# A change to a kernel

A Trainium2 kernel in Tile. Each change is traced through the code before it is run; then its result is given, and at the end why.

## The inputs

From the reference program:

~~~python
D_MODEL = 2048
BATCH = 1
SEQ = 256
DEPTH = 1
N_MEM = 256
LRU_WIDTH = D_MODEL
LRU_BLOCKS = 16
LRU_BLOCK_DIM = LRU_WIDTH // LRU_BLOCKS
CONV_WIDTH = 4
LRU_C = 8.0
HEAD_DIM = 128
N_Q_HEADS = 16
N_KV_HEADS = 4
Q_GROUP = N_Q_HEADS // N_KV_HEADS
WINDOW = 128
BLOCK = 128
N_X_HEADS = 4
X_HEAD_DIM = D_MODEL // N_X_HEADS
D_FF = 4 * D_MODEL
N_BRANCH = 3
ROPE_THETA = 10000.0
EPS = 1e-6
SPLITS = (LRU_WIDTH, LRU_WIDTH, N_Q_HEADS * HEAD_DIM, N_KV_HEADS * HEAD_DIM,
          N_KV_HEADS * HEAD_DIM, N_X_HEADS * X_HEAD_DIM, N_BRANCH * D_MODEL)
kernel_name = 'hybrid_rglru_swa_memxattn_block'
~~~

The reference program's inputs, by name, type and shape:

~~~text
x: float32 [1, 256, 2048]
mem: float32 [1, 256, 2048]
positions: int32 [1, 256]
norm_mix_pre: float32 [1, 2048]
norm_mix_post: float32 [1, 2048]
norm_mem: float32 [1, 2048]
w_in: float32 [1, 2048, 15360]
b_gate: float32 [1, 6144]
conv_w: float32 [1, 4, 2048]
conv_b: float32 [1, 2048]
wr_f: float32 [1, 16, 128, 128]
br_f: float32 [1, 16, 128]
wi_f: float32 [1, 16, 128, 128]
bi_f: float32 [1, 16, 128]
lam_f: float32 [1, 2048]
wr_b: float32 [1, 16, 128, 128]
br_b: float32 [1, 16, 128]
wi_b: float32 [1, 16, 128, 128]
bi_b: float32 [1, 16, 128]
lam_b: float32 [1, 2048]
attn_sink: float32 [1, 16]
w_mem_kv: float32 [1, 2048, 4096]
w_br_lru: float32 [1, 2048, 2048]
w_br_attn: float32 [1, 2048, 2048]
w_br_mem: float32 [1, 2048, 2048]
w_out: float32 [1, 2048, 2048]
norm_mlp_pre: float32 [1, 2048]
norm_mlp_post: float32 [1, 2048]
w_up: float32 [1, 2048, 8192]
w_down: float32 [1, 8192, 2048]
~~~

## The kernel

This version passes the check below. Parts that the changes do not touch are left out, as marked.

~~~python
from collections import deque
from contextlib import ExitStack
import concourse.bass as bass
import concourse.tile as tile
from concourse import mybir
from concourse.masks import make_identity
F32 = mybir.dt.float32
F32R = mybir.dt.float32r
BF16 = mybir.dt.bfloat16
I32 = mybir.dt.int32
AF = mybir.ActivationFunctionType
ALU = mybir.AluOpType
AX = mybir.AxisListType
P = 128
S = 256
D = 2048
KT = D // P
HALF = KT * P // 2
NFF = 4
NCH = 344
NPAGE = 29
EPS = 1e-6
MAGIC = 12582912.0
INV_2PI_NUM = 15915494309189533576888376337251436203445964574046
INV_2PI_DEN = 10 ** 50
TWO_PI = 6.2831850051879883
VEC = {}
def _vec_layout():
    at = 0
    for name, n in (
        ("norm_mix_pre", 16), ("norm_mix_post", 16), ("norm_mem", 16), ("norm_mlp_pre", 16),
        ("norm_mlp_post", 16), ("b_gate", 48), ("conv_w", 64), ("conv_b", 16), ("br_f", 16),
        ("bi_f", 16), ("br_b", 16), ("bi_b", 16), ("lam_f", 16), ("lam_b", 16),
    ):
        VEC[name] = at
        at += n
    return at
NVEC = _vec_layout()
def _pieces(bits, count):
    from fractions import Fraction
    rest = Fraction(INV_2PI_NUM, INV_2PI_DEN)
    out = []
    for _ in range(count):
        e = 0
        while abs(rest) * Fraction(2) ** e < 1:
            e += 1
        scale = Fraction(2) ** (e + bits - 1)
        c = Fraction(round(rest * scale)) / scale
        out.append(float(c))
        rest -= c
    return out
class Body:
    def __init__(self, tc, ctx, io):
        self.tc, self.nc, self.io = tc, tc.nc, io
        ec = ctx.enter_context
        self.const = ec(tc.tile_pool(name="const", bufs=1))
        self.wraw = ec(tc.tile_pool(name="wraw", bufs=5))
        self.wsp = ec(tc.tile_pool(name="wsp", bufs=4))
        self.pages = ec(tc.tile_pool(name="pages", bufs=NPAGE))
        self.tmp = ec(tc.tile_pool(name="tmp", bufs=6))
        self.small = ec(tc.tile_pool(name="small", bufs=6))
        self.pmm = ec(tc.tile_pool(name="pmm", bufs=4, space=bass.MemoryType.PSUM))
        self.psc = ec(tc.tile_pool(name="psc", bufs=2, space=bass.MemoryType.PSUM))
        self.ptp = ec(tc.tile_pool(name="ptp", bufs=1, space=bass.MemoryType.PSUM))
        self.pav = ec(tc.tile_pool(name="pav", bufs=1, space=bass.MemoryType.PSUM))
        self.plan = []
        self.held = {}
        self.bg = deque()
    def page_fp(self, name):
        return self.pages.tile([P, 4, S], F32, tag="pg", name=name)
    def page_act(self, name):
        return self.pages.tile([P, 2, 2 * S], F32R, tag="pg", name=name)
    def act(self, name):
        return [None] * 8, name
    def t1(self, name="t1", bufs=None):
        return self.tmp.tile([P, S], F32, tag="t1", name=name)
    def pump(self, n=1):
        for _ in range(n):
            if self.bg:
                self.bg.popleft()()
    def flush(self):
        while self.bg:
            self.bg.popleft()()
    def part(self, src, hi, lo):
        nc = self.nc
        raw = self.wraw.tile([P, HALF], F32, tag="raw", name="raw")
        nc.sync.dma_start(raw, src)
        nc.scalar.activation(hi, raw, AF.Copy)
        nc.vector.tensor_tensor(lo, raw, hi.bitcast(F32), op=ALU.subtract)
    def emit(self, c, h):
        if c >= NCH or (c, h) in self.held:
            return
        wh = self.wsp.tile([P, HALF], F32R, tag="wh", name="wh")
        wl = self.wsp.tile([P, HALF], F32R, tag="wl", name="wl")
        self.part(self.io["wall"][c][:, h * HALF:(h + 1) * HALF], wh, wl)
        self.held[c, h] = (wh, wl)
    def ahead(self):
        for h in range(2):
            self.emit(len(self.plan), h)
    def chunk(self, spec):
        c = len(self.plan)
        self.plan.append(spec)
        for h in range(2):
            self.emit(c, h)
        return [self.held.pop((c, h)) for h in range(2)]
    def mm(self, ps, w, act, k):
        nc = self.nc
        wh, wl = (x[:, (k % 8) * P:(k % 8 + 1) * P] for x in w[k // 8])
        a = act[k // 2][:, k % 2, :]
        if k == KT - 1:
            nc.tensor.matmul(ps[:, S:], wl, a[:, :S], start=False, stop=False)
            nc.tensor.matmul(ps, wh, a, start=False, stop=True)
        else:
            nc.tensor.matmul(ps, wh, a, start=(k == 0), stop=False)
            nc.tensor.matmul(ps[:, S:], wl, a[:, :S], start=False, stop=False)
    def proj(self, act, spec):
        w = self.chunk(spec)
        ps = self.pmm.tile([P, 2 * S], F32, tag="mm", name="ps")
        for k in range(KT):
            self.mm(ps, w, act, k)
        self.ahead()
        return ps
    def proj2(self, act, specs):
        c = len(self.plan)
        for h in range(2):
            for i in range(2):
                self.emit(c + i, h)
        w = [self.chunk(s) for s in specs]
        ps = [self.pmm.tile([P, 2 * S], F32, tag="mm", name="ps") for _ in range(2)]
        for k in range(KT):
            for i in range(2):
                self.mm(ps[i], w[i], act, k)
        self.ahead()
        return ps
    def proj_one(self, act, spec):
        nc = self.nc
        w = self.chunk(spec)
        ps = self.pmm.tile([P, 2 * S], F32, tag="mm", name="ps")
        o = ps[:, :S]
        for k in range(KT):
            wh, wl = (x[:, (k % 8) * P:(k % 8 + 1) * P] for x in w[k // 8])
            a = act[k // 2][:, k % 2, :]
            nc.tensor.matmul(o, wh, a[:, :S], start=(k == 0), stop=False)
            nc.tensor.matmul(o, wh, a[:, S:], start=False, stop=False)
            nc.tensor.matmul(o, wl, a[:, :S], start=False, stop=(k == KT - 1))
        self.ahead()
        return o
    def proj_tok(self, act, specs, pump=2):
        nc = self.nc
        pst = [self.pmm.tile([P, 512], F32, tag="mm", name="pst") for _ in range(2)]
        for ci, spec in enumerate(specs):
            w = self.chunk(spec)
            for kk in range(4):
                k = ci * 4 + kk
                wh, wl = (x[:, (kk % 2) * 512:(kk % 2 + 1) * 512] for x in w[kk // 2])
                a = act[k // 2][:, k % 2, :]
                for t in range(2):
                    xh = a[:, t * P:(t + 1) * P]
                    xl = a[:, S + t * P:S + (t + 1) * P]
                    nc.tensor.matmul(pst[t], xh, wh, start=(k == 0), stop=False)
                    nc.tensor.matmul(pst[t], xh, wl, start=False, stop=False)
                    nc.tensor.matmul(pst[t], xl, wh, start=False, stop=(k == KT - 1))
            self.ahead()
            self.pump(pump)
        return pst
    def ysum(self, ps, out, r=None):
        t = self.t1("evac")
        self.nc.scalar.activation(t, ps[:, S:2 * S], AF.Copy)
        self.nc.vector.tensor_tensor(out, ps[:, :S], t, op=ALU.add)
        if r is not None:
            self.nc.gpsimd.tensor_tensor(out, out, r, op=ALU.mult)
    def split(self, src, hi, lo):
        self.nc.scalar.activation(hi, src, AF.Copy)
        self.nc.vector.tensor_tensor(lo, src, hi.bitcast(F32), op=ALU.subtract)
    def hl(self, act, t):
        a = act[t // 2]
        return a[:, t % 2, :S], a[:, t % 2, S:]
    def v(self, name, i):
        at = VEC[name] + i
        return self.vec[:, at:at + 1]
    def setup(self):
        nc, io = self.nc, self.io
        c = self.const
        self.vec = c.tile([P, NVEC], F32, name="vec")
        nc.sync.dma_start(self.vec, io["vec"])
        self.ones = c.tile([P, P], F32, name="ones")
        nc.gpsimd.memset(self.ones, 1.0)
        self.eps = c.tile([P, 1], F32, name="eps")
        nc.gpsimd.memset(self.eps, EPS)
        self.sink = c.tile([P, 16], F32, name="sink")
        self.nsink = c.tile([P, 16], F32, name="nsink")
        self.pos = c.tile([P, S], I32, name="pos")
        self.freq = c.tile([P, 1], F32, name="freq")
        self.cos2 = c.tile([P, 2, S], F32, name="cos2")
        self.sin2 = c.tile([P, 2, S], F32, name="sin2")
        self.rate = c.tile([P, 2, 32], F32, name="rate")
    def setup_rest(self):
        nc, io = self.nc, self.io
        c = self.const
        nc.sync.dma_start(self.sink, io["sink"])
        nc.sync.dma_start(self.pos, io["pos"])
        nc.sync.dma_start(self.freq, io["freq"])
        nc.vector.tensor_scalar(self.nsink, self.sink, -1.0, None, op0=ALU.mult)
        self.ident = c.tile([P, P], F32, name="ident")
        make_identity(nc, self.ident)
        self.identb = c.tile([P, P], BF16, name="identb")
        make_identity(nc, self.identb)
        self.masks = []
        for t in range(2):
            m = c.tile([P, P], BF16, name=f"mask{t}")
            nc.gpsimd.memset(m, 0.0)
            sgn = 1 if t == 0 else -1
            nc.gpsimd.affine_select(
                out=m, in_=m, compare_op=ALU.is_ge, fill=-1e30, base=0,
                pattern=[[-sgn, P]], channel_multiplier=sgn,
            )
            self.masks.append(m)
    def rates(self):
        nc = self.nc
        at = VEC["lam_f"]
        lam = self.vec[:, at:at + 32]
        def sm(name):
            return self.const.tile([P, 32], F32, name=name)
        nl, al, z, d, s, s2, p, q = (sm(f"rt_{i}") for i in range(8))
        nc.vector.tensor_scalar(nl, lam, -1.0, None, op0=ALU.mult)
        nc.vector.tensor_tensor(al, lam, nl, op=ALU.max)
        nc.scalar.activation(z, al, AF.Exp, scale=-1.0)
        nc.vector.tensor_scalar(d, z, 2.0, None, op0=ALU.add)
        nc.vector.reciprocal(d, d)
        nc.vector.tensor_tensor(s, z, d, op=ALU.mult)
        nc.vector.tensor_tensor(s2, s, s, op=ALU.mult)
        nc.vector.tensor_scalar(p, s2, 1.0 / 17, None, op0=ALU.mult)
        for k in range(7, 0, -1):
            nc.vector.scalar_tensor_tensor(p, p, 1.0 / (2 * k + 1), s2, op0=ALU.add, op1=ALU.mult)
        nc.vector.scalar_tensor_tensor(q, p, 1.0, s, op0=ALU.add, op1=ALU.mult)
        nc.vector.tensor_scalar(nl, nl, 0.0, None, op0=ALU.max)
        nc.vector.scalar_tensor_tensor(q, q, 2.0, nl, op0=ALU.mult, op1=ALU.add)
        nc.vector.tensor_scalar(self.rate[:, 0, :], q, 8.0, None, op0=ALU.mult)
        nc.vector.tensor_scalar(self.rate[:, 1, :], q, -8.0, None, op0=ALU.mult)
    def rotary(self):
        nc = self.nc
        V = nc.vector
        pg = self.page_fp("rot4")
        ang, lo, n, acc = (pg[:, i, :] for i in range(4))
        hi = self.page_act("roth")[:, 0, :S]
        V.tensor_copy(ang, self.pos)
        V.tensor_scalar(ang, ang, self.freq[:, 0:1], None, op0=ALU.mult)
        V.tensor_copy(hi, ang)
        V.tensor_tensor(lo, ang, hi.bitcast(F32), op=ALU.subtract)
        hif = hi.bitcast(F32)
        c = _pieces(12, 5)
        first = True
        for src, whole, direct in ((hif, c[:3], c[3:]), (lo, c[:2], c[2:4])):
            for x in whole:
                V.tensor_scalar(n, src, x, MAGIC, op0=ALU.mult, op1=ALU.add)
                V.tensor_scalar(n, n, -MAGIC, None, op0=ALU.add)
                if first:
                    V.scalar_tensor_tensor(acc, src, x, n, op0=ALU.mult, op1=ALU.subtract)
                    first = False
                else:
                    V.scalar_tensor_tensor(n, src, x, n, op0=ALU.mult, op1=ALU.subtract)
                    V.tensor_tensor(acc, acc, n, op=ALU.add)
            for x in direct:
                V.scalar_tensor_tensor(acc, src, x, acc, op0=ALU.mult, op1=ALU.add)
        for out, shift in ((self.sin2, 0.0), (self.cos2, 0.25)):
            if shift:
                V.tensor_scalar(acc, acc, shift, None, op0=ALU.add)
            V.tensor_scalar(n, acc, MAGIC, None, op0=ALU.add)
            V.tensor_scalar(n, n, -MAGIC, None, op0=ALU.add)
            V.tensor_tensor(acc, acc, n, op=ALU.subtract)
            nc.scalar.activation(n, acc, AF.Sin, scale=TWO_PI)
            for i in range(2):
                V.tensor_tensor(out[:, i, :], n, self.rx, op=ALU.mult)
    def rstd(self, ps_half, name, bufs=1):
        nc = self.nc
        r = self.tmp.tile([P, S], F32, tag=name, name=name, bufs=bufs)
        nc.scalar.activation(r, ps_half, AF.Sqrt, scale=1.0 / D, bias=self.eps[:, 0:1])
        nc.vector.reciprocal(r, r)
        return r
    def bsum(self, *accs):
        ps = self.psc.tile([P, 2 * S], F32, tag="sc", name="bs")
        for i, a in enumerate(accs):
            self.nc.tensor.matmul(ps[:, :S], self.ones, a, start=(i == 0), stop=(i == len(accs) - 1))
        return ps[:, :S]
    def pair_sq(self, eng, accs, key, y):
        if key not in accs:
            pg = self.page_fp("sq" + key)
            accs[key], accs[key, "t"] = pg[:, 0:2, :], pg[:, 2:4, :]
            eng.tensor_tensor(accs[key], y, y, op=ALU.mult)
        else:
            sq, t = accs[key], accs[key, "t"]
            eng.tensor_tensor(t, y, y, op=ALU.mult)
            eng.tensor_tensor(sq, sq, t, op=ALU.add)
    def square_into(self, acc, y, first):
        nc = self.nc
        if first:
            nc.gpsimd.tensor_tensor(acc, y, y, op=ALU.mult)
        else:
            t = self.t1("sqr")
            nc.gpsimd.tensor_tensor(t, y, y, op=ALU.mult)
            nc.gpsimd.tensor_tensor(acc, acc, t, op=ALU.add)
    def scaled_split(self, src, gcol, hi, lo):
        self.nc.scalar.activation(hi, src, AF.Identity, scale=gcol)
        self.nc.vector.scalar_tensor_tensor(lo, src, gcol, hi.bitcast(F32), op0=ALU.mult, op1=ALU.subtract)
    def by_token(self, r, name):
        nc = self.nc
        col = self.const.tile([P, 2], F32, name=name)
        for t in range(2):
            ps = self.psc.tile([P, 2 * S], F32, tag="sc", name="rt")
            nc.tensor.transpose(ps[:, :P], r[:, t * P:(t + 1) * P], self.ident)
            nc.vector.tensor_copy(col[:, t:t + 1], ps[:, 0:1])
        return col
    def first_act(self):
        nc = self.nc
        hm, accs = [], {}
        pages = [self.page_fp("xp") for _ in range(4)]
        for i in range(8):
            xp = pages[i // 2][:, 2 * (i % 2):2 * (i % 2) + 2, :]
            nc.sync.dma_start(xp, self.io["xT"][:, 2 * i:2 * i + 2, :])
            if i in (0, 1):
                self.emit(i, 0)
            hm.append(self.page_act("hm"))
            for j in range(2):
                self.scaled_split(xp[:, j, :], self.v("norm_mix_pre", 2 * i + j), *self.hl(hm, 2 * i + j))
        for c in range(2):
            self.emit(c, 1)
        for i in range(8):
            xp = pages[i // 2][:, 2 * (i % 2):2 * (i % 2) + 2, :]
            if i < 4:
                self.pair_sq(nc.gpsimd, accs, "p", xp)
            else:
                self.pair_sq(nc.vector, accs, "d", xp)
        self.accs = accs
        return hm
    def pair_rstd(self, accs, name):
        p, d = accs["p"], accs["d"]
        return self.rstd(self.bsum(p[:, 0, :], p[:, 1, :], d[:, 0, :], d[:, 1, :]), name)
    def mem_tasks(self, mn):
        nc = self.nc
        accs, box = {}, {}
        def load(g):
            def go():
                box[g] = self.page_fp("mp")
                nc.sync.dma_start(box[g], self.io["memT"][:, 4 * g:4 * g + 4, :])
                for i in range(2):
                    self.pair_sq(nc.gpsimd, accs, "p", box[g][:, 2 * i:2 * i + 2, :])
            return go
        def norm(k):
            def go():
                if k % 2 == 0:
                    mn.append(self.page_act("mn"))
                self.scaled_split(box[k // 4][:, k % 4, :], self.v("norm_mem", k), *self.hl(mn, k))
            return go
        def stat():
            p = accs["p"]
            self.rm = self.rstd(self.bsum(p[:, 0, :], p[:, 1, :]), "rm")
            self.rmcol = self.by_token(self.rm, "rmcol")
        out = []
        for g in range(4):
            out.append(load(g))
            out += [norm(4 * g + i) for i in range(4)]
        return out + [stat]
    def lru_group(self, g, hm, ylru, pump):
        nc = self.nc
        xrp = self.tmp.tile([P, 4, 260], F32, tag="xrp", name="xrp", bufs=1)
        nc.gpsimd.memset(xrp[:, :, 0:1], 0.0)
        nc.gpsimd.memset(xrp[:, :, S + 1:S + 3], 0.0)
        xc = self.page_fp("xc")
        xca = [self.page_act("xca") for _ in range(2)]
        gl = self.page_fp("gl")
        def conv(b):
            n = 4 * g + b
            o = xc[:, b, :]
            nc.vector.tensor_scalar(o, xrp[:, b, 0:S], self.v("conv_w", n), self.v("conv_b", n),
                                    op0=ALU.mult, op1=ALU.add)
            for j in range(1, 4):
                nc.vector.scalar_tensor_tensor(o, xrp[:, b, j:j + S], self.v("conv_w", 16 * j + n), o,
                                               op0=ALU.mult, op1=ALU.add)
            self.split(o, *self.hl(xca, b))
        b0 = 0
        if g == 0:
            pss = self.proj2(hm, [("F", "w_in", b * P) for b in range(2)])
            self.rx = self.pair_rstd(self.accs, "rx")
            for b in range(2):
                self.ysum(pss[b], xrp[:, b, 1:S + 1], self.rx)
                conv(b)
            self.startup()
            self.pump(pump)
            b0 = 2
        for b in range(b0, 4):
            ps = self.proj(hm, ("F", "w_in", (4 * g + b) * P))
            self.ysum(ps, xrp[:, b, 1:S + 1], self.rx)
            conv(b)
            self.pump(pump)
        for b in range(4):
            ps = self.proj(hm, ("F", "w_in", D + (4 * g + b) * P))
            self.ysum(ps, gl[:, b, :], self.rx)
            self.pump(pump)
        rp = [self.page_fp("rp") for _ in range(2)]
        ip = [self.page_fp("ip") for _ in range(2)]
        tt = nc.gpsimd.tensor_tensor
        box = {}
        def gate_weights(i):
            def go():
                pair = [self.pages.tile([P, HALF], F32R, tag="pg", name="gw") for _ in range(2)]
                self.part(self.io["wgate"][g][:, i * HALF:(i + 1) * HALF], *pair)
                box["w", i] = pair
            return go
        def gates(b, d):
            def go():
                n = 4 * g + b
                gh, gw = box["w", b // 2]
                xh, xl = self.hl(xca, b)
                ps = self.psc.tile([P, 2, S], F32, tag="sc", name="gps")
                for m in range(2):
                    at = (b % 2) * 512 + (2 * d + m) * P
                    wh, wl = gh[:, at:at + P], gw[:, at:at + P]
                    nc.tensor.matmul(ps[:, m, :], wh, xh, start=True, stop=False)
                    nc.tensor.matmul(ps[:, m, :], wh, xl, start=False, stop=False)
                    nc.tensor.matmul(ps[:, m, :], wl, xh, start=False, stop=True)
                sfx = "fb"[d]
                nc.scalar.activation(rp[d][:, b, :], ps[:, 0, :], AF.Sigmoid, bias=self.v("br_" + sfx, n))
                nc.scalar.activation(ip[d][:, b, :], ps[:, 1, :], AF.Sigmoid, bias=self.v("bi_" + sfx, n))
            return go
        def decay(d, b):
            def go():
                if b == 0:
                    box["T", d] = self.page_fp("T")
                    tt(ip[d], ip[d], xc, op=ALU.mult)
                T = box["T", d]
                at = 16 * d + 4 * g + b
                nc.scalar.activation(T[:, b, :], rp[d][:, b, :], AF.Tanh, scale=self.rate[:, 0, at:at + 1])
                nc.scalar.activation(rp[d][:, b, :], rp[d][:, b, :], AF.Exp, scale=self.rate[:, 1, at:at + 1])
            return go
        def beta(d):
            def go():
                a2 = self.page_fp("a2")
                tt(a2, rp[d], rp[d], op=ALU.mult)
                T = box["T", d]
                nc.vector.scalar_tensor_tensor(T, a2, 1.0, T, op0=ALU.add, op1=ALU.mult)
            return go
        def root(d):
            def go():
                T = box["T", d]
                nc.scalar.activation(T, T, AF.Sqrt)
                tt(ip[d], ip[d], T, op=ALU.mult)
            return go
        def gelu():
            nc.scalar.activation(gl, gl, AF.Gelu_apprx_tanh)
        def scan(d, b):
            def go():
                a, u, h = rp[d][:, b, :], ip[d][:, b, :], box["T", d][:, b, :]
                if d:
                    a, u, h = a[:, S - 1::-1], u[:, S - 1::-1], h[:, S - 1::-1]
                nc.vector.tensor_tensor_scan(h, a, u, 0.0, op0=ALU.mult, op1=ALU.add)
            return go
        def merge(b2):
            def go():
                s = slice(2 * b2, 2 * b2 + 2)
                tf, tb = box["T", 0], box["T", 1]
                tt(tf[:, s, :], tf[:, s, :], tb[:, s, :], op=ALU.add)
                nc.vector.tensor_tensor(gl[:, s, :], gl[:, s, :], tf[:, s, :], op=ALU.mult)
                pg = self.page_act("ylru")
                ylru.append(pg)
                self.split(gl[:, s, :], pg[:, :, :S], pg[:, :, S:])
            return go
        for i in range(2):
            self.bg.append(gate_weights(i))
            self.bg.extend(gates(b, d) for b in (2 * i, 2 * i + 1) for d in range(2))
        self.bg.extend(decay(d, b) for d in range(2) for b in range(4))
        self.bg.extend([beta(0), beta(1), root(0), root(1), gelu])
        for b in range(4):
            self.bg.extend([scan(0, b), scan(1, b)])
        self.bg.extend([merge(0), merge(1)])
    def rope_pair(self, act, specs):
        nc = self.nc
        ab = self.tmp.tile([P, 2, S], F32, tag="ab", name="ab", bufs=2)
        for i, spec in enumerate(specs):
            ps = self.proj(act, spec)
            self.ysum(ps, ab[:, i, :])
            self.pump(4)
        c2 = self.tmp.tile([P, 2, S], F32, tag="c2", name="c2", bufs=1)
        nc.gpsimd.tensor_tensor(c2, ab, self.cos2, op=ALU.mult)
        nc.gpsimd.tensor_tensor(ab, ab, self.sin2, op=ALU.mult)
        nc.gpsimd.tensor_tensor(c2[:, 0, :], c2[:, 0, :], ab[:, 1, :], op=ALU.subtract)
        nc.gpsimd.tensor_tensor(c2[:, 1, :], c2[:, 1, :], ab[:, 0, :], op=ALU.add)
        pg = self.page_act("rot")
        self.split(c2, pg[:, :, :S], pg[:, :, S:])
        return pg
    def softmax(self, ps, scale, head=None):
        nc = self.nc
        sm = self.small
        mx = sm.tile([P, 2], F32, tag="mx", name="mx")
        nc.vector.reduce_max(mx, ps, axis=AX.X)
        if head is None:
            nc.vector.tensor_scalar(mx, mx, -scale, None, op0=ALU.mult)
        else:
            nc.vector.tensor_scalar(mx, mx, -scale, self.nsink[:, head:head + 1], op0=ALU.mult, op1=ALU.min)
        pr = self.tmp.tile([P, 2, S], F32, tag="pr", name="pr", bufs=3)
        den = sm.tile([P, 2], F32, tag="den", name="den")
        for t in range(2):
            nc.scalar.activation(pr[:, t, :], ps[:, t, :], AF.Exp, bias=mx[:, t:t + 1], scale=scale,
                                 accum_out=den[:, t:t + 1])
        if head is not None:
            es = sm.tile([P, 2], F32, tag="es", name="es")
            nc.scalar.activation(es, mx, AF.Exp, bias=self.sink[:, head:head + 1], scale=1.0)
            nc.vector.tensor_tensor(den, den, es, op=ALU.add)
        nc.vector.reciprocal(den, den)
        for t in range(2):
            nc.vector.tensor_scalar(pr[:, t, :], pr[:, t, :], den[:, t:t + 1], None, op0=ALU.mult)
        return pr
    def p_transposed(self, pr):
        nc = self.nc
        tp = self.ptp.tile([P, 2, S], F32, tag="tp", name="tp")
# ... lines 515 to 517 left out
        pt = self.page_act("pt")
# ... lines 519 to 521 left out
    def attend(self, pt, vh, vl, at, hi, lo):
        nc = self.nc
        av = self.pav.tile([P, 2 * S], F32, tag="av", name="av")
        for kt in range(2):
            wh, wl = vh[:, kt, at:at + P], vl[:, kt, at:at + P]
            nc.tensor.matmul(av[:, :S], wh, pt[:, kt, :S], start=(kt == 0), stop=False)
            nc.tensor.matmul(av[:, :S], wh, pt[:, kt, S:], start=False, stop=False)
            nc.tensor.matmul(av[:, :S], wl, pt[:, kt, :S], start=False, stop=(kt == 1))
        nc.scalar.activation(hi, av[:, :S], AF.Copy)
        nc.vector.tensor_tensor(lo, av[:, :S], hi.bitcast(F32), op=ALU.subtract)
    def tok_split(self, pst, col, names):
        nc = self.nc
        vh = self.pages.tile([P, 2, 512], F32R, tag="pg", name=names[0])
        vl = self.pages.tile([P, 2, 512], F32R, tag="pg", name=names[1])
        for t in range(2):
            r = col[:, t:t + 1]
            nc.scalar.activation(vh[:, t, :], pst[t], AF.Identity, scale=r)
            nc.vector.scalar_tensor_tensor(vl[:, t, :], pst[t], r, vh[:, t, :].bitcast(F32),
                                           op0=ALU.mult, op1=ALU.subtract)
        return vh, vl
    def head_tasks(self, head, qa, sub, ka, vh, vl, yattn):
        nc = self.nc
        rows = slice(64 * sub, 64 * sub + 64)
        kv = head // 4
        box = {}
        def scores():
            ps = self.psc.tile([P, 2, S], F32, tag="sc", name="sc")
            for t in range(2):
                o = ps[:, t, :]
                far = ps[:, t, (1 - t) * P:(2 - t) * P]
                for part in range(2):
                    qh = qa[rows, part, t * P:(t + 1) * P]
                    ql = qa[rows, part, S + t * P:S + (t + 1) * P]
                    kh, kl = ka[rows, part, :S], ka[rows, part, S:]
                    nc.tensor.matmul(o, qh, kh, start=(part == 0), stop=False)
                    if part == 0:
                        nc.tensor.matmul(far, self.identb, self.masks[t], start=False, stop=False)
                    nc.tensor.matmul(o, qh, kl, start=False, stop=False)
                    nc.tensor.matmul(o, ql, kh, start=False, stop=(part == 1))
            box["ps"] = ps
        def soft():
            box["pr"] = self.softmax(box["ps"], 128.0 ** -0.5, head)
        def trans():
            box["pt"] = self.p_transposed(box["pr"])
        def av():
            if yattn[head // 2] is None:
                yattn[head // 2] = self.page_act("yattn")
            self.attend(box["pt"], vh, vl, (kv % 4) * P, *self.hl(yattn, head))
        return [scores, soft, trans, av]
    def mem_head(self, h, hm, mn, ymem):
        nc = self.nc
        qm = [self.page_act("qm") for _ in range(2)]
        for i in range(4):
            ps = self.proj(hm, ("F", "w_in", 7168 + (4 * h + i) * P))
            t = self.t1("y")
            self.ysum(ps, t, self.rx)
            self.split(t, *self.hl(qm, i))
            self.pump(2)
        mk = [self.page_act("mk") for _ in range(2)]
        for i in range(4):
            ps = self.proj(mn, ("F", "w_mem_kv", (4 * h + i) * P))
            t = self.t1("y")
            self.ysum(ps, t, self.rm)
            self.split(t, *self.hl(mk, i))
            self.pump(2)
        box = {}
        def scores():
            ps = self.psc.tile([P, 2, S], F32, tag="sc", name="msc")
            for t in range(2):
                o = ps[:, t, :]
                for i in range(4):
                    kh, kl = self.hl(mk, i)
                    qh, ql = self.hl(qm, i)
                    qh, ql = qh[:, t * P:(t + 1) * P], ql[:, t * P:(t + 1) * P]
                    nc.tensor.matmul(o, qh, kh, start=(i == 0), stop=False)
                    nc.tensor.matmul(o, qh, kl, start=False, stop=False)
                    nc.tensor.matmul(o, ql, kh, start=False, stop=(i == 3))
            box["ps"] = ps
        def soft():
            box["pr"] = self.softmax(box["ps"], 512.0 ** -0.5)
        def trans():
            box["pt"] = self.p_transposed(box["pr"])
        self.bg.extend([scores, soft, trans])
        pst = self.proj_tok(mn, [("T", "w_mem_kv", D + 512 * h, c) for c in range(4)])
        self.flush()
        mvh, mvl = self.tok_split(pst, self.rmcol, ("mvh", "mvl"))
        def av(i):
            def go():
                if i % 2 == 0:
                    ymem.append(self.page_act("ymem"))
                self.attend(box["pt"], mvh, mvl, i * P, *self.hl(ymem, 4 * h + i))
            return go
        self.bg.extend([av(i) for i in range(4)])
    def gate(self, j, n, hm):
        nc = self.nc
        ps = self.proj(hm, ("F", "w_in", 9216 + j * D + n * P))
        g = self.t1("gate")
        self.ysum(ps, g, self.rx)
        nc.scalar.activation(g, g, AF.Sigmoid, bias=self.v("b_gate", 16 * j + n))
        return g
    def branch(self, j, wname, n, y, g, out, prev):
        nc = self.nc
        ps = self.proj(y, ("F", wname, n * P))
        t = self.t1("br")
        self.ysum(ps, t)
        if prev is None:
            nc.gpsimd.tensor_tensor(out, t, g, op=ALU.mult)
        else:
            nc.gpsimd.tensor_tensor(t, t, g, op=ALU.mult)
            nc.gpsimd.tensor_tensor(out, t, prev, op=ALU.add)
    def startup(self):
        self.setup_rest()
        self.rates()
        self.bg.append(self.rotary)
    def run(self):
        nc = self.nc
        self.setup()
        hm = self.first_act()
        ylru, kact = [], []
        for g in range(4):
            self.lru_group(g, hm, ylru, 4)
            if g < 2:
                kact.append(self.rope_pair(hm, [("R", 6144, g, 0, 0), ("R", 6144, g, 0, 1)]))
            elif g == 2:
                self.rxcol = self.by_token(self.rx, "rxcol")
                pst = self.proj_tok(hm, [("T", "w_in", 6656, c) for c in range(4)], 4)
                vh, vl = self.tok_split(pst, self.rxcol, ("vh", "vl"))
        yattn = [None] * 8
        for gp in range(2):
            for j in range(4):
                qa = self.rope_pair(hm, [("Q", 4096, gp, j, 0), ("Q", 4096, gp, j, 1)])
                h0 = self.head_tasks(8 * gp + j, qa, 0, kact[gp], vh, vl, yattn)
                h1 = self.head_tasks(8 * gp + 4 + j, qa, 1, kact[gp], vh, vl, yattn)
                for a, b in zip(h0, h1):
                    self.bg.extend([a, b])
        merged = []
        for n in range(KT):
            if n % 4 == 0:
                merged.append(self.page_fp("merged"))
            g = self.gate(0, n, hm)
            self.pump(4)
            self.branch(0, "w_br_lru", n, ylru, g, merged[n // 4][:, n % 4, :], None)
            self.pump(4)
        self.flush()
        mn = []
        self.bg.extend(self.mem_tasks(mn))
        for n in range(KT):
            g = self.gate(1, n, hm)
# ... lines 670 to 687 left out
        acc = self.tmp.tile([P, S], F32, tag="sqacc", name="zacc", bufs=1)
# ... lines 689 to 708 left out
        accs = {}
        h2 = []
        for i in range(8):
            s = slice(2 * (i % 2), 2 * (i % 2) + 2)
            o, x = z[i // 2][:, s, :], x1[i // 2][:, s, :]
            for j in range(2):
                nc.gpsimd.tensor_tensor(o[:, j, :], o[:, j, :], r, op=ALU.mult)
            nc.vector.tensor_tensor(x, x, o, op=ALU.add)
            h2.append(self.page_act("h2"))
            for j in range(2):
                self.scaled_split(x[:, j, :], self.v("norm_mlp_pre", 2 * i + j), *self.hl(h2, 2 * i + j))
        ups = self.proj2(h2, [("F", "w_up", n * P) for n in range(2)])
        for i in range(8):
            s = slice(2 * (i % 2), 2 * (i % 2) + 2)
            x = x1[i // 2][:, s, :]
            if i < 4:
                self.pair_sq(nc.gpsimd, accs, "p", x)
            else:
                self.pair_sq(nc.vector, accs, "d", x)
        r2 = self.pair_rstd(accs, "r2")
        z2 = []
        acc = self.tmp.tile([P, S], F32, tag="sqacc", name="oacc", bufs=1)
        for q in range(NFF):
            u = []
            for n in range(KT):
                if q == 0 and n < 2:
                    ps = ups[n]
                else:
                    ps = self.proj(h2, ("F", "w_up", q * D + n * P))
                t = self.t1("y")
                self.ysum(ps, t, r2)
                nc.vector.scalar_tensor_tensor(t, t, 0.0, t, op0=ALU.max, op1=ALU.mult)
                if n % 2 == 0:
                    u.append(self.page_act("u"))
                self.split(t, *self.hl(u, n))
            for n in range(KT):
                if q == 0 and n % 4 == 0:
                    z2.append(self.page_fp("z2"))
# ... lines 747 to 773 left out
def _pack(plan, w):
    import numpy as np
    wall = np.empty((NCH, P, KT * P), np.float32)
    half = np.arange(64)
    def feature(m, cols):
        return m[:, cols].reshape(KT, P, P).transpose(1, 0, 2).reshape(P, KT * P)
    for c, spec in enumerate(plan):
        kind = spec[0]
        if kind == "F":
            m, at = w[spec[1]], spec[2]
            wall[c] = feature(m, slice(at, at + P))
        elif kind == "D":
            m, at = w["w_down"][spec[1] * D:(spec[1] + 1) * D], spec[2]
            wall[c] = feature(m, slice(at, at + P))
        elif kind == "R":
            base, gp, _, part = spec[1:]
            cols = [base + (2 * gp + s) * P + 64 * part + half for s in range(2)]
            wall[c] = feature(w["w_in"], np.concatenate(cols))
        elif kind == "Q":
            base, gp, j, part = spec[1:]
            cols = [base + (8 * gp + 4 * s + j) * P + 64 * part + half for s in range(2)]
            wall[c] = feature(w["w_in"], np.concatenate(cols))
        elif kind == "T":
            m, at, ci = w[spec[1]], spec[2], spec[3]
            wall[c] = m[ci * 512:(ci + 1) * 512, at:at + 512].reshape(4, P, 512).transpose(1, 0, 2).reshape(P, 2048)
    return wall
def kernel(**inputs):
    import numpy as np
    import concourse.bacc as bacc
    from concourse.bass_utils import run_bass_kernel_spmd
    a = {k: np.asarray(v) for k, v in inputs.items()}
    w = {k: a[k][0] for k in a if k not in ("x", "mem", "positions")}
    def cols(m):
        return m.reshape(-1, P).T
    arrays = {
# ... lines 809 to 813 left out
        "freq": np.tile(np.float32(10000.0) ** (-np.arange(64, dtype=np.float32) / np.float32(64)), 2)
# ... lines 815 to 817 left out
    io = {
        n: nc.dram_tensor(n, v.shape, mybir.dt.from_np(v.dtype), kind="ExternalInput").ap()
# ... lines 820 to 823 left out
    io["wgate"] = nc.dram_tensor("wgate", (4, P, KT * P), F32, kind="ExternalInput").ap()
    io["wall"] = nc.dram_tensor("wall", (NCH, P, KT * P), F32, kind="ExternalInput").ap()
    io["out"] = nc.dram_tensor("out", (P, KT, S), F32, kind="ExternalOutput").ap()
# ... lines 827 to 834 left out
~~~

## The check

Each version is built for the chip and then run in the instruction-level simulator with its race detector on. The run must end, and the outputs must be finite and agree with the reference within bounds. A version can fail by a data race, a semaphore race, a deadlock, NaN or inf, wrong values, a read of memory that it has not written, or a refusal by the build. The simulator fills memory that was never written with NaN and refuses most reads of bytes that still belong to an earlier tile. Tile gives a tile its slot at its first write; tiles of one tag take their slots in the order in which the code first writes them, while other ready work may be reordered; a deadlock over slots is found when the kernel is built.

## Change 1, to the kernel above

~~~diff
--- before.py
+++ after.py
@@ -120,17 +120,24 @@
             self.mm(ps, w, act, k)
         self.ahead()
         return ps
-    def proj2(self, act, specs):
-        c = len(self.plan)
-        for h in range(2):
-            for i in range(2):
-                self.emit(c + i, h)
-        w = [self.chunk(s) for s in specs]
-        ps = [self.pmm.tile([P, 2 * S], F32, tag="mm", name="ps") for _ in range(2)]
-        for k in range(KT):
-            for i in range(2):
-                self.mm(ps[i], w[i], act, k)
-        self.ahead()
+    def quad(self, act, specs):
+        nc = self.nc
+        ps = [self.pmm.tile([P, 2 * S], F32, tag="mm", name="ps") for _ in range(4)]
+        for ci, spec in enumerate(specs):
+            w = self.chunk(spec)
+            for kk in range(4):
+                k = 4 * ci + kk
+                a = act[k // 2][:, k % 2, :]
+                first, last = k == 0, k == KT - 1
+                for i in range(4):
+                    at = (kk % 2) * 512 + i * P
+                    wh, wl = (x[:, at:at + P] for x in w[kk // 2])
+                    if last:
+                        nc.tensor.matmul(ps[i][:, S:], wl, a[:, :S], start=False, stop=False)
+                    nc.tensor.matmul(ps[i], wh, a, start=first, stop=last)
+                    if not last:
+                        nc.tensor.matmul(ps[i][:, S:], wl, a[:, :S], start=False, stop=False)
+            self.ahead()
         return ps
     def proj_one(self, act, spec):
         nc = self.nc
@@ -191,8 +198,8 @@
         self.nsink = c.tile([P, 16], F32, name="nsink")
         self.pos = c.tile([P, S], I32, name="pos")
         self.freq = c.tile([P, 1], F32, name="freq")
-        self.cos2 = c.tile([P, 2, S], F32, name="cos2")
-        self.sin2 = c.tile([P, 2, S], F32, name="sin2")
+        self.cosr = c.tile([P, S], F32, name="cosr")
+        self.sinr = c.tile([P, S], F32, name="sinr")
         self.rate = c.tile([P, 2, 32], F32, name="rate")
     def setup_rest(self):
         nc, io = self.nc, self.io
@@ -237,40 +244,53 @@
         nc.vector.scalar_tensor_tensor(q, q, 2.0, nl, op0=ALU.mult, op1=ALU.add)
         nc.vector.tensor_scalar(self.rate[:, 0, :], q, 8.0, None, op0=ALU.mult)
         nc.vector.tensor_scalar(self.rate[:, 1, :], q, -8.0, None, op0=ALU.mult)
-    def rotary(self):
+    def rotary_tasks(self):
         nc = self.nc
         V = nc.vector
-        pg = self.page_fp("rot4")
-        ang, lo, n, acc = (pg[:, i, :] for i in range(4))
-        hi = self.page_act("roth")[:, 0, :S]
-        V.tensor_copy(ang, self.pos)
-        V.tensor_scalar(ang, ang, self.freq[:, 0:1], None, op0=ALU.mult)
-        V.tensor_copy(hi, ang)
-        V.tensor_tensor(lo, ang, hi.bitcast(F32), op=ALU.subtract)
-        hif = hi.bitcast(F32)
-        c = _pieces(12, 5)
-        first = True
-        for src, whole, direct in ((hif, c[:3], c[3:]), (lo, c[:2], c[2:4])):
-            for x in whole:
+        box = {}
+        def begin():
+            pg = self.page_fp("rot4")
+            box["v"] = [pg[:, i, :] for i in range(4)]
+            ang, lo, n, acc = box["v"]
+            hi = self.page_act("roth")[:, 0, :S]
+            box["hi"] = hi.bitcast(F32)
+            V.tensor_copy(ang, self.pos)
+            V.tensor_scalar(ang, ang, self.freq[:, 0:1], None, op0=ALU.mult)
+            V.tensor_copy(hi, ang)
+            V.tensor_tensor(lo, ang, hi.bitcast(F32), op=ALU.subtract)
+            V.memset(acc, 0.0)
+        def whole(name, x):
+            def go():
+                _, lo, n, acc = box["v"]
+                src = box["hi"] if name == "hi" else lo
                 V.tensor_scalar(n, src, x, MAGIC, op0=ALU.mult, op1=ALU.add)
                 V.tensor_scalar(n, n, -MAGIC, None, op0=ALU.add)
-                if first:
-                    V.scalar_tensor_tensor(acc, src, x, n, op0=ALU.mult, op1=ALU.subtract)
-                    first = False
-                else:
-                    V.scalar_tensor_tensor(n, src, x, n, op0=ALU.mult, op1=ALU.subtract)
-                    V.tensor_tensor(acc, acc, n, op=ALU.add)
-            for x in direct:
-                V.scalar_tensor_tensor(acc, src, x, acc, op0=ALU.mult, op1=ALU.add)
-        for out, shift in ((self.sin2, 0.0), (self.cos2, 0.25)):
-            if shift:
-                V.tensor_scalar(acc, acc, shift, None, op0=ALU.add)
-            V.tensor_scalar(n, acc, MAGIC, None, op0=ALU.add)
-            V.tensor_scalar(n, n, -MAGIC, None, op0=ALU.add)
-            V.tensor_tensor(acc, acc, n, op=ALU.subtract)
-            nc.scalar.activation(n, acc, AF.Sin, scale=TWO_PI)
-            for i in range(2):
-                V.tensor_tensor(out[:, i, :], n, self.rx, op=ALU.mult)
+                V.scalar_tensor_tensor(n, src, x, n, op0=ALU.mult, op1=ALU.subtract)
+                V.tensor_tensor(acc, acc, n, op=ALU.add)
+            return go
+        def direct(name, xs):
+            def go():
+                acc = box["v"][3]
+                src = box["hi"] if name == "hi" else box["v"][1]
+                for x in xs:
+                    V.scalar_tensor_tensor(acc, src, x, acc, op0=ALU.mult, op1=ALU.add)
+            return go
+        def wave(out, shift):
+            def go():
+                _, lo, n, acc = box["v"]
+                if shift:
+                    V.tensor_scalar(acc, acc, shift, None, op0=ALU.add)
+                V.tensor_scalar(n, acc, MAGIC, None, op0=ALU.add)
+                V.tensor_scalar(n, n, -MAGIC, None, op0=ALU.add)
+                V.tensor_tensor(acc, acc, n, op=ALU.subtract)
+                nc.scalar.activation(out, acc, AF.Sin, scale=TWO_PI)
+                nc.gpsimd.tensor_tensor(out, out, self.rx, op=ALU.mult)
+                if not shift:
+                    nc.gpsimd.tensor_scalar(out[:64], out[:64], -1.0, None, op0=ALU.mult)
+            return go
+        c = _pieces(12, 5)
+        return ([begin] + [whole("hi", x) for x in c[:3]] + [whole("lo", x) for x in c[:2]]
+                + [direct("hi", c[3:]), direct("lo", c[2:4]), wave(self.sinr, 0.0), wave(self.cosr, 0.25)])
     def rstd(self, ps_half, name, bufs=1):
         nc = self.nc
         r = self.tmp.tile([P, S], F32, tag=name, name=name, bufs=bufs)
@@ -317,24 +337,17 @@
         for i in range(8):
             xp = pages[i // 2][:, 2 * (i % 2):2 * (i % 2) + 2, :]
             nc.sync.dma_start(xp, self.io["xT"][:, 2 * i:2 * i + 2, :])
-            if i in (0, 1):
-                self.emit(i, 0)
             hm.append(self.page_act("hm"))
+            if i < 2:
+                self.emit(0, i)
             for j in range(2):
                 self.scaled_split(xp[:, j, :], self.v("norm_mix_pre", 2 * i + j), *self.hl(hm, 2 * i + j))
-        for c in range(2):
-            self.emit(c, 1)
         for i in range(8):
-            xp = pages[i // 2][:, 2 * (i % 2):2 * (i % 2) + 2, :]
-            if i < 4:
-                self.pair_sq(nc.gpsimd, accs, "p", xp)
-            else:
-                self.pair_sq(nc.vector, accs, "d", xp)
+            self.pair_sq(nc.gpsimd, accs, "p", pages[i // 2][:, 2 * (i % 2):2 * (i % 2) + 2, :])
         self.accs = accs
         return hm
     def pair_rstd(self, accs, name):
-        p, d = accs["p"], accs["d"]
-        return self.rstd(self.bsum(p[:, 0, :], p[:, 1, :], d[:, 0, :], d[:, 1, :]), name)
+        return self.rstd(self.bsum(*(accs[k][:, i, :] for k in "pd" if k in accs for i in range(2))), name)
     def mem_tasks(self, mn):
         nc = self.nc
         accs, box = {}, {}
@@ -352,8 +365,7 @@
                 self.scaled_split(box[k // 4][:, k % 4, :], self.v("norm_mem", k), *self.hl(mn, k))
             return go
         def stat():
-            p = accs["p"]
-            self.rm = self.rstd(self.bsum(p[:, 0, :], p[:, 1, :]), "rm")
+            self.rm = self.pair_rstd(accs, "rm")
             self.rmcol = self.by_token(self.rm, "rmcol")
         out = []
         for g in range(4):
@@ -377,21 +389,19 @@
                 nc.vector.scalar_tensor_tensor(o, xrp[:, b, j:j + S], self.v("conv_w", 16 * j + n), o,
                                                op0=ALU.mult, op1=ALU.add)
             self.split(o, *self.hl(xca, b))
-        b0 = 0
         if g == 0:
-            pss = self.proj2(hm, [("F", "w_in", b * P) for b in range(2)])
+            pss = self.quad(hm, [("T", "w_in", 0, c) for c in range(4)])
             self.rx = self.pair_rstd(self.accs, "rx")
-            for b in range(2):
+            self.startup()
+            for b in range(4):
                 self.ysum(pss[b], xrp[:, b, 1:S + 1], self.rx)
                 conv(b)
-            self.startup()
-            self.pump(pump)
-            b0 = 2
-        for b in range(b0, 4):
-            ps = self.proj(hm, ("F", "w_in", (4 * g + b) * P))
-            self.ysum(ps, xrp[:, b, 1:S + 1], self.rx)
-            conv(b)
-            self.pump(pump)
+        else:
+            for b in range(4):
+                ps = self.proj(hm, ("F", "w_in", (4 * g + b) * P))
+                self.ysum(ps, xrp[:, b, 1:S + 1], self.rx)
+                conv(b)
+                self.pump(pump)
         for b in range(4):
             ps = self.proj(hm, ("F", "w_in", D + (4 * g + b) * P))
             self.ysum(ps, gl[:, b, :], self.rx)
@@ -472,21 +482,18 @@
         for b in range(4):
             self.bg.extend([scan(0, b), scan(1, b)])
         self.bg.extend([merge(0), merge(1)])
-    def rope_pair(self, act, specs):
-        nc = self.nc
-        ab = self.tmp.tile([P, 2, S], F32, tag="ab", name="ab", bufs=2)
-        for i, spec in enumerate(specs):
-            ps = self.proj(act, spec)
-            self.ysum(ps, ab[:, i, :])
-            self.pump(4)
-        c2 = self.tmp.tile([P, 2, S], F32, tag="c2", name="c2", bufs=1)
-        nc.gpsimd.tensor_tensor(c2, ab, self.cos2, op=ALU.mult)
-        nc.gpsimd.tensor_tensor(ab, ab, self.sin2, op=ALU.mult)
-        nc.gpsimd.tensor_tensor(c2[:, 0, :], c2[:, 0, :], ab[:, 1, :], op=ALU.subtract)
-        nc.gpsimd.tensor_tensor(c2[:, 1, :], c2[:, 1, :], ab[:, 0, :], op=ALU.add)
-        pg = self.page_act("rot")
-        self.split(c2, pg[:, :, :S], pg[:, :, S:])
-        return pg
+    def rope(self, act, spec, hi, lo):
+        nc = self.nc
+        ps = self.proj(act, spec)
+        y = self.t1("ry")
+        self.ysum(ps, y)
+        w = self.tmp.tile([P, S], F32, tag="swap", name="swap", bufs=3)
+        nc.gpsimd.dma_start(w[:64], y[64:])
+        nc.gpsimd.dma_start(w[64:], y[:64])
+        nc.gpsimd.tensor_tensor(y, y, self.cosr, op=ALU.mult)
+        nc.gpsimd.tensor_tensor(w, w, self.sinr, op=ALU.mult)
+        nc.gpsimd.tensor_tensor(y, y, w, op=ALU.add)
+        self.split(y, hi, lo)
     def softmax(self, ps, scale, head=None):
         nc = self.nc
         sm = self.small
@@ -539,25 +546,21 @@
             nc.vector.scalar_tensor_tensor(vl[:, t, :], pst[t], r, vh[:, t, :].bitcast(F32),
                                            op0=ALU.mult, op1=ALU.subtract)
         return vh, vl
-    def head_tasks(self, head, qa, sub, ka, vh, vl, yattn):
-        nc = self.nc
-        rows = slice(64 * sub, 64 * sub + 64)
+    def head_tasks(self, head, qa, ka, vh, vl, yattn):
+        nc = self.nc
         kv = head // 4
         box = {}
         def scores():
             ps = self.psc.tile([P, 2, S], F32, tag="sc", name="sc")
+            kh, kl = self.hl(ka, kv)
             for t in range(2):
                 o = ps[:, t, :]
                 far = ps[:, t, (1 - t) * P:(2 - t) * P]
-                for part in range(2):
-                    qh = qa[rows, part, t * P:(t + 1) * P]
-                    ql = qa[rows, part, S + t * P:S + (t + 1) * P]
-                    kh, kl = ka[rows, part, :S], ka[rows, part, S:]
-                    nc.tensor.matmul(o, qh, kh, start=(part == 0), stop=False)
-                    if part == 0:
-                        nc.tensor.matmul(far, self.identb, self.masks[t], start=False, stop=False)
-                    nc.tensor.matmul(o, qh, kl, start=False, stop=False)
-                    nc.tensor.matmul(o, ql, kh, start=False, stop=(part == 1))
+                qh, ql = (x[:, t * P:(t + 1) * P] for x in qa)
+                nc.tensor.matmul(o, qh, kh, start=True, stop=False)
+                nc.tensor.matmul(far, self.identb, self.masks[t], start=False, stop=False)
+                nc.tensor.matmul(o, qh, kl, start=False, stop=False)
+                nc.tensor.matmul(o, ql, kh, start=False, stop=True)
             box["ps"] = ps
         def soft():
             box["pr"] = self.softmax(box["ps"], 128.0 ** -0.5, head)
@@ -566,7 +569,7 @@
         def av():
             if yattn[head // 2] is None:
                 yattn[head // 2] = self.page_act("yattn")
-            self.attend(box["pt"], vh, vl, (kv % 4) * P, *self.hl(yattn, head))
+            self.attend(box["pt"], vh, vl, kv * P, *self.hl(yattn, head))
         return [scores, soft, trans, av]
     def mem_head(self, h, hm, mn, ymem):
         nc = self.nc
@@ -631,8 +634,7 @@
             nc.gpsimd.tensor_tensor(out, t, prev, op=ALU.add)
     def startup(self):
         self.setup_rest()
-        self.rates()
-        self.bg.append(self.rotary)
+        self.bg.append(self.rates)
     def run(self):
         nc = self.nc
         self.setup()
@@ -640,20 +642,28 @@
         ylru, kact = [], []
         for g in range(4):
             self.lru_group(g, hm, ylru, 4)
-            if g < 2:
-                kact.append(self.rope_pair(hm, [("R", 6144, g, 0, 0), ("R", 6144, g, 0, 1)]))
-            elif g == 2:
+            if g == 0:
+                self.bg.extend(self.rotary_tasks())
+            elif g < 3:
+                kact.append(self.page_act("kact"))
+                for i in (2 * g - 2, 2 * g - 1):
+                    self.rope(hm, ("F", "w_in", 6144 + i * P), *self.hl(kact, i))
+                    self.pump(4)
+            else:
                 self.rxcol = self.by_token(self.rx, "rxcol")
                 pst = self.proj_tok(hm, [("T", "w_in", 6656, c) for c in range(4)], 4)
                 vh, vl = self.tok_split(pst, self.rxcol, ("vh", "vl"))
         yattn = [None] * 8
-        for gp in range(2):
-            for j in range(4):
-                qa = self.rope_pair(hm, [("Q", 4096, gp, j, 0), ("Q", 4096, gp, j, 1)])
-                h0 = self.head_tasks(8 * gp + j, qa, 0, kact[gp], vh, vl, yattn)
-                h1 = self.head_tasks(8 * gp + 4 + j, qa, 1, kact[gp], vh, vl, yattn)
-                for a, b in zip(h0, h1):
-                    self.bg.extend([a, b])
+        for i in range(8):
+            qa = self.page_act("qa")
+            pair = []
+            for j in range(2):
+                a = qa[:, j, :S], qa[:, j, S:]
+                self.rope(hm, ("F", "w_in", 4096 + (2 * i + j) * P), *a)
+                pair.append(self.head_tasks(2 * i + j, a, kact, vh, vl, yattn))
+                self.pump(4)
+            for a, b in zip(*pair):
+                self.bg.extend([a, b])
         merged = []
         for n in range(KT):
             if n % 4 == 0:
@@ -717,7 +727,7 @@
             h2.append(self.page_act("h2"))
             for j in range(2):
                 self.scaled_split(x[:, j, :], self.v("norm_mlp_pre", 2 * i + j), *self.hl(h2, 2 * i + j))
-        ups = self.proj2(h2, [("F", "w_up", n * P) for n in range(2)])
+        ups = self.quad(h2, [("T", "w_up", 0, c) for c in range(4)])
         for i in range(8):
             s = slice(2 * (i % 2), 2 * (i % 2) + 2)
             x = x1[i // 2][:, s, :]
@@ -731,7 +741,7 @@
         for q in range(NFF):
             u = []
             for n in range(KT):
-                if q == 0 and n < 2:
+                if q == 0 and n < 4:
                     ps = ups[n]
                 else:
                     ps = self.proj(h2, ("F", "w_up", q * D + n * P))
@@ -785,14 +795,6 @@
         elif kind == "D":
             m, at = w["w_down"][spec[1] * D:(spec[1] + 1) * D], spec[2]
             wall[c] = feature(m, slice(at, at + P))
-        elif kind == "R":
-            base, gp, _, part = spec[1:]
-            cols = [base + (2 * gp + s) * P + 64 * part + half for s in range(2)]
-            wall[c] = feature(w["w_in"], np.concatenate(cols))
-        elif kind == "Q":
-            base, gp, j, part = spec[1:]
-            cols = [base + (8 * gp + 4 * s + j) * P + 64 * part + half for s in range(2)]
-            wall[c] = feature(w["w_in"], np.concatenate(cols))
         elif kind == "T":
             m, at, ci = w[spec[1]], spec[2], spec[3]
             wall[c] = m[ci * 512:(ci + 1) * 512, at:at + 512].reshape(4, P, 512).transpose(1, 0, 2).reshape(P, 2048)
~~~

### Trace

1. The diff in order.
 - `proj2` becomes `quad`: four "mm" PSUM tiles, four "T" chunks.
 - `cos2`/`sin2` [P,2,S] become `cosr`/`sinr` [P,S] in `const`.
 - `rotary` becomes `rotary_tasks`, a list of closures using one "rot4" page and one "roth" page.
 - `first_act` emits chunk 0 halves 0 and 1, and squares only on GpSimd under key "p".
 - `pair_rstd` sums whatever keys exist; `stat` uses it.
 - `lru_group` g=0 uses `quad`, calls `startup` before the evacuations and drops its pump there.
 - `rope_pair` becomes `rope`: a swap by two GpSimd-queue DMAs, tag "swap" with 3 buffers.
 - `head_tasks` takes 128-partition operands.
 - `startup` queues `rates` instead of running it, and no longer queues the rotary work.
 - `run` appends `rotary_tasks()` after group 0, does K at g=1 and g=2, V at g=3, then Q per head.
 - The MLP uses `quad` for four up tiles.
 - `_pack` loses kinds "R" and "Q".

2. `quad` layout. For kind "T", `_pack` puts row `512*ci + 128*kk + p`, column `col`, at `kk*512 + col`. A half is HALF = 1024 columns, so kk=0,1 lie in `w[0]` and kk=2,3 in `w[1]`, at `(kk % 2) * 512 + i * P`. Trip ci=0, kk=0: k=0, `act[0][:, 0, :]`, at = 0..384. Middle trip ci=2, kk=1: k=9, `act[4][:, 1, :]`, at = 512..896 of `w[0]`. Last ci=3, kk=3: k=15, `act[7][:, 1, :]`, `w[1]`. The indices agree with the packing.

3. `quad` accumulation. At k=0 the full-width `wh` matmul carries `start=first` and covers all 512 columns of its bank. The `wl` matmul then adds to `[:, S:]`. At k=15 the `wl` part precedes the full-width matmul with `stop=last`. Each `ps[i]` is its own 2 KiB bank, so no group clears another's has_written bits; the Trainium skill's PSUM page limits the clearing to the bank holding the output. Closed.

4. PSUM slots. Does holding four of four "mm" slots block anything? In group 0 the next "mm" tile is the gl projection, after `self.ysum(pss[b], ...)` has read all four. `pair_rstd` uses "sc" in another pool. In the MLP, tile n=4 is first written after `ysum` of `ups[0]`. No cycle through these slots.

5. Chunk count. Group 0's first four projections were four "F" chunks and are now four "T" chunks. K was 4 and stays 4, Q was 16 and stays 16, V is 4 still, and four up tiles still take four chunks. NCH = 344 therefore still fits. `emit(0, i)` stores (0,0) and (0,1), which `chunk` at c=0 pops; each `ahead` prepares the next.

6. `pair_rstd`. For `accs` with only "p" the generator gives two slices; with "p" and "d" it gives four. `bsum` sets start on the first and stop on the last. The sum over all 16 feature tiles is complete in both uses.

7. Rotary mathematics. `V.memset(acc, 0.0)` precedes the first addition into `acc`. `wave(self.sinr, 0.0)` writes the sine, multiplies by `self.rx`, and negates partitions 0–63. Then `rope` forms y·cos + swapped·sin: the lower half gives y1·cos − y2·sin, the upper half y2·cos + y1·sin. The printed "freq" array repeats 64 frequencies twice, matching the 128 rows. The operands of the GpSimd operations are all SBUF, which that engine may access. The formula holds, provided the tables are written first.

8. The swap. The two DMAs read `y` and write both halves of `w`; afterwards `y` is overwritten by `tensor_tensor(y, y, self.cosr, ...)`. These are declared accesses to whole tiles or slices, so Tile's tracking orders the overwrite after the DMA reads and the read of `w` after its writes.

9. `rates`. Is `self.rate` written before `decay` reads it? `startup` appends it while the queue is empty, and group 0's first gl `pump` pops it. The `decay` closures are appended afterwards. Closed by `self.bg.append(self.rates)` standing ahead of them.

10. Who writes `cosr` and `sinr` before `rope` reads them? The queue must be counted.
 - Group 0 appends gate work: 2 × (1 + 4) = 10.
 - `decay`: 8, total 18. The list `[beta(0), beta(1), root(0), root(1), gelu]`: 5, total 23.
 - Scans: 8, total 31. Merges: 2, total 33.
 - Then `self.bg.extend(self.rotary_tasks())` adds 1 + 3 + 2 + 2 + 2 = 10, at positions 34 to 43; `sinr` is position 42, `cosr` position 43.

11. Pops before the first `rope`. Within `lru_group(0)` the pumps find only `rates`, since its own tasks are appended at its end. In `lru_group(1, ..., 4)` the xr loop pumps 4 × 4 = 16 and the gl loop 4 × 4 = 16, total 32. `proj`, `ysum` and `conv` do not pump. So when `lru_group(1)` returns, `merge(1)` of group 0 and all ten rotary tasks still wait, followed by group 1's 33.

12. First `rope` trip, g=1, i=0. `kact.append(self.page_act("kact"))`, then `self.rope(hm, ("F", "w_in", 6144 + 0), ...)`. `rope` issues `tensor_tensor(y, y, self.cosr, ...)` and `tensor_tensor(w, w, self.sinr, ...)`. Not even `begin` has run. Only afterwards does `self.pump(4)` pop `merge(1)`, `begin` and two `whole` tasks.

13. Second trip, g=1, i=1. The next `rope` again reads both tables; the pump after it pops three `whole` tasks and one `direct`. `wave` is reached only in the next group's pumps. Both K heads 0 and 1 therefore use unwritten tables.

14. Could reordering by the scheduler save it? Dependencies come from the order in which the code issues accesses: here read first, write later. The later `wave` is ordered after the read as a write after a read, not before it. `setup` only makes the tiles by `c.tile(...)`; no memset fills them. The old code queued `self.rotary` in group 0's `startup`, ahead of that group's tasks; the moved position removed that cover.

15. Remaining places. `head_tasks` uses `self.hl(ka, kv)`: kv=0..3 maps to `kact[kv // 2]`, matching heads 2g−2 and 2g−1. The mask matmul follows a start over all 256 columns of `o`. `vh`, `vl` are produced at g=3, before the Q loop. SBUF shrinks: the tables lose 2 KiB, and "ab" and "c2" lose 6 KiB against 3 KiB for "swap". The partly omitted `run` and `p_transposed` lines come after the finding or do not write the tables.

16. Weighing. The read of `cosr` and `sinr` with no earlier write is certain on every schedule, because 32 pops precede it and 43 are needed. The bytes are never written at that point; NaN in the scores would be a consequence met later. The forecast is a read of unwritten memory at the first `rope`, with a refusal at build or a NaN report as the less likely forms of the same fault.

Verdict before the run: it reads memory that it has not written, or goes out of bounds (chance of passing: 3 in 100).

### Result

The version read memory that it had not written, or went out of bounds.

~~~text
RuntimeError: Attempt to read data for sbuf tensor cosr_95 (id: 13) accessed memory that's uninitialized
~~~

## Trying a fix

Steps 10 to 13 found this fault. `cosr_95` in the message is the table `self.cosr`, which `rope` reads first at g=1. The rotary tasks must finish before that read. Queuing them in `startup` achieves this without draining other work, and it covers `sinr` as well.

~~~diff
--- before.py
+++ after.py
@@ -636,4 +636,5 @@
         self.setup_rest()
         self.bg.append(self.rates)
+        self.bg.extend(self.rotary_tasks())
     def run(self):
         nc = self.nc
@@ -644,5 +645,5 @@
             self.lru_group(g, hm, ylru, 4)
             if g == 0:
-                self.bg.extend(self.rotary_tasks())
+                continue
             elif g < 3:
                 kact.append(self.page_act("kact"))
~~~

`rates` and ten rotary tasks make 11 entries; the four gl pumps of group 0 pop up to 16, so both waves are issued before any `rope`. `self.rx`, `pos` and `freq` are written earlier. The rotary pages bring group 0 to about 19 of 29. The main risk is a fault hidden so far: page slots are nearly full while the last heads overlap `merged`, and the DMA swap and `quad` are untested. The queue still drains group 3's merges before `ylru` is read. Chance of passing: 83 in 100.

The patched version passed the check.

The run passes: the uninitialized read is gone, and the page slots held. `quad` and the two swap DMAs, open risks in the forecast, met no fault under the check. The patch cures the fault by placing the producers ahead and adds no wait of its own. It gives up only the rotary work's place behind group 0's gate tasks. The two hunks were not run apart, and the patched version was not run on a chip.

## Why change 1 failed

The rule is that a write traced later cannot feed an earlier read; it comes from the code's order and Tile's dependency tracking. Before the change, `self.bg.append(self.rotary)` in `startup` protected these lines: it stood ahead of group 0's own tasks, and the pumps of that group popped it before any `rope_pair`.

On a chip the code would multiply K heads 0 and 1 by whatever SBUF held, so the values would be wrong there too (not run).

The trace in hindsight. Steps 10 to 13 decided it, and their figures agree with a recount. Step 14 rightly denies that scheduling could help. Step 7 takes "freq" from a printed line whose neighbours are left out, and step 15 passes over left-out lines of `run` and `p_transposed`. The first result left `quad`, the packing and the swap unjudged; the patched version keeps them and passes, which settles them for the check.

To carry over. When work moves into a queue of deferred tasks, count the tasks ahead of each producer and the pops made before its first consumer is issued; the producer must be popped before that read is traced.
